# A change to a kernel

A Trainium2 kernel in Tile for eight cores. Each change is traced through the code before it is run; then its result is given, and at the end why.

## The inputs

From the reference program:

~~~python
D_MODEL = 1024
BATCH = 1
SEQ = 512
DEPTH = 2
HEAD_DIM = 64
N_HEADS = D_MODEL // HEAD_DIM
D_MIX = N_HEADS * HEAD_DIM
GLA_HEADS = N_HEADS // 4
NSA_HEADS = N_HEADS // 2
NSA_KV_HEADS = NSA_HEADS // 4
RET_HEADS = N_HEADS - GLA_HEADS - NSA_HEADS
GLA_W = GLA_HEADS * HEAD_DIM
NSA_W = NSA_HEADS * HEAD_DIM
NSA_KV_W = NSA_KV_HEADS * HEAD_DIM
RET_W = RET_HEADS * HEAD_DIM
GLA_LOWRANK = 16
GLA_TAU = 16.0
CHUNK = 64
CMP_LEN = 32
CMP_STRIDE = 16
CMP_HIDDEN = 128
SLC_LEN = 64
SLC_TOPK = 16
WINDOW = 512
Q_BLOCK = 128
ROPE_THETA = 10000.0
D_FF = 2816
FFN_HALF = 0.5
NORM_EPS = 1e-6
NEG_INF = -1e30
FORCED_SCORE = 1e4
N_ADA = 9
IN_SIZES = (GLA_W, GLA_W, GLA_W, GLA_W, GLA_LOWRANK,
            NSA_W, NSA_KV_W, NSA_KV_W, NSA_KV_W, NSA_KV_W, NSA_KV_W, NSA_KV_W, 3 * NSA_HEADS,
            RET_W, RET_W, RET_W, RET_W)
IN_W = sum(IN_SIZES)
IN_SPLITS = tuple(int(s) for s in np.cumsum(IN_SIZES)[:-1])
kernel_name = 'hybrid_gla_nsa_retnet_macaron_adaln'
def setup_float32(seed: int = 0) -> dict:
    key = jax.random.key(0)
    ks = jax.random.split(key, 23)
    f32 = jnp.float32
    def nrm(k, shape, scale):
        return jax.random.normal(k, shape, f32) * scale
    L, D = DEPTH, D_MODEL
    cmp_in = CMP_LEN * HEAD_DIM
    return {
        'x': nrm(ks[0], (BATCH, SEQ, D), 1.0),
        'c': nrm(ks[1], (BATCH, D), 1.0),
        'w_ada': nrm(ks[2], (L, D, N_ADA * D), 0.5 * D ** -0.5),
        'b_ada': nrm(ks[3], (L, N_ADA * D), 0.02),
        'norm_g': 1.0 + nrm(ks[4], (L, 3, D), 0.05),
        'ffn1_in': nrm(ks[5], (L, D, 2 * D_FF), D ** -0.5),
        'ffn1_out': nrm(ks[6], (L, D_FF, D), D_FF ** -0.5),
        'w_in': nrm(ks[7], (L, D, IN_W), D ** -0.5),
        'gla_a2': nrm(ks[8], (L, GLA_LOWRANK, GLA_W), GLA_LOWRANK ** -0.5),
        'gla_a_bias': nrm(ks[9], (L, GLA_W), 0.1),
        'gla_norm_g': 1.0 + nrm(ks[10], (L, HEAD_DIM), 0.05),
        'nsa_pe_k': nrm(ks[11], (L, CMP_LEN, HEAD_DIM), 0.1),
        'nsa_pe_v': nrm(ks[12], (L, CMP_LEN, HEAD_DIM), 0.1),
        'nsa_w1_k': nrm(ks[13], (L, cmp_in, CMP_HIDDEN), cmp_in ** -0.5),
        'nsa_w2_k': nrm(ks[14], (L, CMP_HIDDEN, HEAD_DIM), CMP_HIDDEN ** -0.5),
        'nsa_w1_v': nrm(ks[15], (L, cmp_in, CMP_HIDDEN), cmp_in ** -0.5),
        'nsa_w2_v': nrm(ks[16], (L, CMP_HIDDEN, HEAD_DIM), CMP_HIDDEN ** -0.5),
        'nsa_gate_bias': nrm(ks[17], (L, 3 * NSA_HEADS), 0.1),
        'ret_norm_g': 1.0 + nrm(ks[18], (L, HEAD_DIM), 0.05),
        'w_out': nrm(ks[19], (L, D_MIX, D), D_MIX ** -0.5),
        'ffn2_in': nrm(ks[20], (L, D, 2 * D_FF), D ** -0.5),
        'ffn2_out': nrm(ks[21], (L, D_FF, D), D_FF ** -0.5),
        'final_norm_g': 1.0 + nrm(ks[22], (D,), 0.05),
    }
def setup_float32(seed=0):
    import zlib
    import numpy as np
    out = dict(_drawn_inputs(seed))
    spreads = {}
    factors = {'gla_a_bias': 8.0,
     'gla_norm_g': 7.096,
     'nsa_pe_k': 8.0,
     'nsa_pe_v': 6.659,
     'nsa_w1_k': 3.261,
     'nsa_w2_k': 3.159,
     'nsa_gate_bias': 8.0,
     'ret_norm_g': 7.678}
    for name, (base, spread) in spreads.items():
        noise = np.random.default_rng([zlib.crc32(name.encode()), seed]).standard_normal(out[name].shape)
        drawn = base * np.exp(spread * noise) if base else spread * noise
        out[name] = jnp.asarray(drawn.astype(out[name].dtype))
    for name, factor in factors.items():
        out[name] = (out[name] * factor).astype(out[name].dtype)
    return out
def setup_inputs():
    return {k: jnp.asarray(v).astype(jnp.bfloat16) for k, v in setup_float32(0).items()}
~~~

## The kernel

This version passes the check below. Parts that the changes do not touch are left out, as marked.

~~~python
import math
import numpy as np
import ml_dtypes
import concourse.tile as tile
from concourse import bass, mybir
BF = mybir.dt.bfloat16
F32 = mybir.dt.float32
ACT = mybir.ActivationFunctionType
ALU = mybir.AluOpType
AX = mybir.AxisListType.X
G8 = [list(range(8))]
PSUM = bass.MemoryType.PSUM
L, D, T = 2, 1024, 512
DFF = 2816
FS = DFF // 8
NP = 2
TP = T // NP
TO = TP // 8
NQ = TP // 128
NCH = TP // 64
NEG = -1e30
PACE = 700.0
DEPTH_Q = 3
EPS = 1e-6
AXES = ("core_a", "core_b", "hbm")
def input_shard_spec():
    return {
        "w_ada": (None, AXES, None),
        "c": (None, AXES),
        "ffn1_out": (None, AXES, None),
        "ffn2_out": (None, AXES, None),
    }
# ... lines 33 to 47 left out
    one, zero = np.ones_like(c64), np.zeros_like(s64)
# ... lines 49 to 75 left out
def kernel(tc, ins, outs):
    nc = tc.nc
    V, S, GP, PE, SP = nc.vector, nc.scalar, nc.gpsimd, nc.tensor, nc.sync
    out = outs[0].rearrange("b t d -> (b t) d")
    x_in = ins["x"].rearrange("b t d -> (b t) d")
    LO, HI = slice(0, 64), slice(64, 128)
    from contextlib import ExitStack
    cn = {k: nc.inline_tensor(v, name="cst_" + k) for k, v in _consts().items()}
    with ExitStack() as es:
        E = es.enter_context
        cp = E(tc.sbuf_pool(name="const", bufs=1))
# ... lines 87 to 89 left out
        fm = E(tc.tile_pool(name="fm", bufs=2, space=PSUM))
        mm = E(tc.tile_pool(name="mm", bufs=2, space=PSUM))
        tpp = E(tc.tile_pool(name="tp", bufs=2, space=PSUM))
        acp = E(tc.tile_pool(name="ac", bufs=2, space=PSUM))
        last = [None]
        DEP = mybir.DependencyInfo(mybir.DependencyClass.Sync, mybir.DependencyReason.DATA)
        pe_ns = [0.0]
        def mmul(out_, pace=True, **k):
            last[0] = PE.matmul(out_, **k)
            n = 1
            for d_ in out_.shape[1:]:
                n *= d_
            if pace:
                pe_ns[0] += max(25.0, n * 0.52)
            if pace and pe_ns[0] > PACE and pacing[0]:
                pe_ns[0] = 0.0
                held = last[0]
                pump()
                last[0] = held
            return last[0]
        def warm(dst, n):
            for _ in range(n):
                PE.matmul(dst, lhsT=ones[:], rhs=idle[:], start=True, stop=True)
        K = tc.keep_in_program_order
        loads = []
        pacing = [False]
        gated = [False]
        issued = []
        def pump(n=1):
            for _ in range(n):
                while loads:
                    f = loads.pop(0)
                    i = f()
                    if len(issued) >= DEPTH_Q:
                        tc.add_manual_dep(i.ins, issued[-DEPTH_Q].ins.name, DEP, reason="bounded loads in flight")
                    if gated[0] and last[0] is not None:
                        tc.add_manual_dep(i.ins, last[0].ins.name, DEP, reason="load paced by the matmuls")
                    if not f.small:
                        issued.append(i)
                        break
        def flush(tag):
            while any(f.tag == tag for f in loads):
                pump()
        def queue(tag, out_fn, src, small=False):
            def f():
                return SP.dma_start(out=out_fn(), in_=src)
            f.tag = tag
            f.small = small
            loads.append(f)
        def psfm(shape):
            return fm.tile(shape, F32, name="psfm", tag="fm")
        def big(p, shape):
            return psfm(shape) if p else psmm(shape)
        def psmm(shape, dt=F32):
            return mm.tile(shape, dt, name="psmm", tag="mm")
        def pstp(shape, dt=BF):
            return tpp.tile(shape, dt, name="pstp", tag="tp")
        def psex(shape):
            return acp.tile(shape, F32, name="psex", tag="ac")
        def psac(shape, dt=F32):
            return acp.tile(shape, dt, name="psac", tag="ac")
        def ctile(name, shape, dt, src, eng=None):
            t = cp.tile(shape, dt, name=name)
            (eng or SP).dma_start(out=t[:], in_=src)
            return t
        S.preload_act_table_set("natural_log_exp_and_others")
        ada0 = [wp.tile([128, 9 * 128], BF, name="wada", tag="wada", bufs=8) for _ in range(2)]
        SP.dma_start(out=ada0[0][:], in_=ins["w_ada"][0, :, 0:1152])
        SP.dma_start(out=ada0[1][:, 0:896], in_=ins["w_ada"][0, :, 1152:2048])
        ccol = ctile("ccol", [128, 1], BF, ins["c"][0].unsqueeze(1), S)
        vs1 = cp.tile([128, 128], BF, name="vs1")
        vs2 = cp.tile([72, 128], BF, name="vs2")
        ba = ins["b_ada"].rearrange("l (r q) -> l r q", q=128)
        ident = ctile("ident", [128, 128], BF, cn["ident"][:, :], S)
        S.dma_start(out=vs1[0:72, :], in_=ba[0])
        S.dma_start(out=vs1[72:120, :], in_=ins["norm_g"].rearrange("l s (k q) -> (l s k) q", q=128))
        S.dma_start(out=vs1[120:128, :], in_=ins["final_norm_g"].rearrange("(k q) -> k q", q=128))
        S.dma_start(out=vs2[:, :], in_=ba[1])
        pid = SP.partition_id()
# ... lines 169 to 171 left out
        for p in range(NP):
            xr_ = ap.tile([TO, 1024], BF, name="xraw", tag="fs")
            SP.dma_start(out=xr_[:], in_=x_in[bass.ds(pid * TO + p * TP, TO), :])
            xraw.append(xr_)
        ADA = [(0, 0, 16), (0, 16, 48), (0, 48, 72), (1, 0, 72)]
        wada = {}
        def load_ada(i):
            l, a, b = ADA[i]
            for s0 in range(a, b, 9):
                s1 = min(b, s0 + 9)
                def alloc(i=i, s0=s0, s1=s1):
                    t = wp.tile([128, 9 * 128], BF, name="wada", tag="wada", bufs=8)
                    wada[(i, s0)] = t
                    return t[:, 0:(s1 - s0) * 128]
                queue(("ada", i), alloc, ins["w_ada"][l, :, s0 * 128:s1 * 128])
        wada[(0, 0)], wada[(0, 9)] = ada0
        win, wout = {}, {}
        def load_ffn(l, w):
            nm = ("ffn1", "ffn2")[w]
            src = ins[nm + "_in"][l].rearrange("(k p) n -> p k n", p=128)
            def win_alloc(h, k):
                if (l, w) not in win:
                    win[(l, w)] = wp.tile([128, 8, 2 * FS], BF, name="win", tag="win")
                return win[(l, w)][:, k:k + 2, h * FS:(h + 1) * FS]
            def wout_alloc(i, n):
                if (l, w) not in wout:
                    wout[(l, w)] = wp.tile([128, 3, 1024], BF, name="wout", tag="wout")
                return wout[(l, w)][0:n, i, :]
            tag = ("ffn", l, w)
            for h in range(2):
                for k in (0, 2, 4, 6):
                    queue(tag, lambda h=h, k=k: win_alloc(h, k), src[:, k:k + 2, bass.ds(pid * FS + h * DFF, FS)])
            for i, n in enumerate((128, 128, 96)):
                queue(tag, lambda i=i, n=n: wout_alloc(i, n), ins[nm + "_out"][l, i * 128:i * 128 + n, :])
        load_ffn(0, 0)
        pump(99)
        load_ada(1)
        pump(4)
        mw = {}
        def load_mix(l):
            src = ins["w_in"][l].rearrange("(k p) n -> p k n", p=128)
            lin = grp * 2344 + hh * 64
            tiles = {}
            mw[l] = tiles
            spec = {"wf": ([128, 8, 464], 2), "wv": ([128, 8, 259], 2), "w1": ([128, 32, 128], 1), "w2": ([128, 2, 64], 2),
                    "wo": ([128, 8, 1024], 1), "pe": ([32, 128], 2), "a2": ([80, 64], 2), "sv": ([128, 1], 2),
                    "gb": ([128, 3], 2), "ngr": ([128, 2, 64], 2)}
            def t(nm):
                if nm not in tiles:
                    tiles[nm] = wp.tile(spec[nm][0], BF, name=nm, tag=nm, bufs=spec[nm][1])
                return tiles[nm]
            def q(nm, view, s_):
                queue(("mix", l), lambda: view(t(nm)), s_, small=nm not in ("wf", "wv", "w1", "wo"))
            fc = [(1040 + pid * 64), lin, 1808 + grp * 64, lin + 256, 1552 + grp * 64, 1680 + grp * 64, 2064 + grp * 64]
            q("pe", lambda x: x[:, 0:64], ins["nsa_pe_k"][l])
            q("pe", lambda x: x[:, 64:128], ins["nsa_pe_v"][l])
            q("a2", lambda x: x[64:80], ins["gla_a2"][l][:, bass.ds(hh * 64, 64)])
            q("sv", lambda x: x[HI, 0:1], ins["gla_a_bias"][l, bass.ds(hh * 64, 64)].unsqueeze(1))
            q("ngr", lambda x: x[:, 0, :], ins["gla_norm_g"][l].partition_broadcast(128))
            q("ngr", lambda x: x[:, 1, :], ins["ret_norm_g"][l].partition_broadcast(128))
            q("gb", lambda x: x[:], ins["nsa_gate_bias"][l, bass.ds(pid * 3, 3)].partition_broadcast(128))
            q("w2", lambda x: x[:, 0, :], ins["nsa_w2_k"][l])
            q("w2", lambda x: x[:, 1, :], ins["nsa_w2_v"][l])
            q("wf", lambda x: x[:, :, 448:464], src[:, :, 1024:1040])
            for i, c0 in enumerate(fc):
                q("wf", lambda x, i=i: x[:, :, i * 64:(i + 1) * 64], src[:, :, bass.ds(c0, 64)])
            for i, c0 in enumerate([1936 + grp * 64, 2192 + grp * 64, lin + 512, lin + 768]):
                q("wv", lambda x, i=i: x[:, :, i * 64:(i + 1) * 64], src[:, :, bass.ds(c0, 64)])
            q("wv", lambda x: x[:, :, 256:259], src[:, :, bass.ds(2320 + pid * 3, 3)])
            for h in range(2):
                for nm, r in (("nsa_w1_k", LO), ("nsa_w1_v", HI)):
                    q("w1", lambda x, r=r, h=h: x[r, h * 16:h * 16 + 16],
                      ins[nm][l, h * 1024:h * 1024 + 1024, :].rearrange("(l d) n -> d l n", d=64))
            if l == 0:
                load_ada(2)
            w_out = ins["w_out"][l]
            for h in range(4):
                q("wo", lambda x, h=h: x[LO, 2 * h:2 * h + 2], w_out[256 + 128 * h:384 + 128 * h].rearrange("(r d) n -> d r n", d=64))
            for h in range(4):
                r0 = 128 * h if h < 2 else 768 + 128 * (h - 2)
                q("wo", lambda x, h=h: x[HI, 2 * h:2 * h + 2], w_out[r0:r0 + 128].rearrange("(r d) n -> d r n", d=64))
        def sigmoid(dst, src):
            S.activation(dst, src, ACT.Exp, scale=-1.0)
            S.activation(dst, dst, ACT.Ln, bias=1.0)
            S.activation(dst, dst, ACT.Exp, scale=-1.0)
        ones = cp.tile([128, 128], BF, name="ones")
        idle = cp.tile([128, 256], BF, name="idle")
        V.memset(idle[:], 0.0)
        epsc = cp.tile([128, 1], F32, name="epsc")
        V.memset(epsc[:], EPS)
        V.memset(ones[:], 1.0 / 1024)
        csil = cp.tile([128, 2], F32, name="csil")
        sigmoid(csil[:, 0:1], ccol[:])
        cs = cp.tile([128, 1], BF, name="cs")
        V.tensor_tensor(cs[:], csil[:, 0:1], ccol[:], op=ALU.mult)
        vsT = cp.tile([128, 200], F32, name="vsT")
        pt = pstp([128, 200])
        PE.transpose(pt[:, 0:128], vs1[:], ident[:])
        PE.transpose(pt[:, 128:200], vs2[:], ident[0:72, 0:72])
        V.tensor_copy(vsT[:], pt[:])
        bcol = {0: 0, 1: 128}
        gnorm = lambda l, s: vsT[:, 72 + l * 24 + s * 8: 72 + l * 24 + s * 8 + 8]
        fing = vsT[:, 120:128]
        mod = [cp.tile([128, 72], F32, name=f"mod{l}") for l in range(L)]
        Am = [cp.tile([128, 3, 8], F32, name=f"Am{l}") for l in range(L)]
        Gm = [cp.tile([128, 3, 8], F32, name=f"Gm{l}") for l in range(L)]
        marks = {}
        ORDER = mybir.DependencyInfo(mybir.DependencyClass.NoSync, mybir.DependencyReason.DATA)
        def order(inst, key):
            if key in marks:
                tc.add_manual_dep(inst.ins, marks[key].ins.name, ORDER, reason="issue order")
        def emit_ada(i):
            l, a, b = ADA[i]
            n = b - a
            flush(("ada", i))
            snd = cp.tile([128, n], F32, name=f"adas{i}")
            ps = psac([128, 72])
            for s0 in range(a, b, 9):
                t = wada[(i, s0)]
                for j in range(s0, min(b, s0 + 9)):
                    mi = PE.matmul(ps[:, j - a:j - a + 1], lhsT=t[:, (j - s0) * 128:(j - s0 + 1) * 128], rhs=cs[:], start=True, stop=True)
                    if i and j == a:
                        K(mi)
            cpi = V.tensor_copy(snd[:], ps[:, 0:n])
            if i:
                K(cpi)
            rcv = ap.tile([128, 8, 72], F32, name="adar", tag="adar", bufs=1)[:, :, 0:n]
            with tc.collective(replica_groups=G8, shared_outs=[rcv], sems=1, stream="ada") as cc:
                inc = cc.remote_dma_broadcast_einops(rcv, snd[:], remote_sem=cc.sems[0], repeat="R p f -> S p R f")
                cc.wait_inc(cc.sems[0], inc, acquire=[rcv])
            m = mod[l]
            V.tensor_reduce(m[:, a:b], rcv.rearrange("p r j -> p j r"), axis=AX, op=ALU.add)
            V.tensor_tensor(m[:, a:b], m[:, a:b], vsT[:, bcol[l] + a:bcol[l] + b], op=ALU.add)
            for s in range(3):
                if a <= (3 * s + 1) * 8 < b:
                    V.scalar_tensor_tensor(Am[l][:, s, :], m[:, (3 * s + 1) * 8:(3 * s + 2) * 8], 1.0, gnorm(l, s),
                                           op0=ALU.add, op1=ALU.mult)
                if a <= (3 * s + 2) * 8 < b:
                    marks[("ada", i)] = V.tensor_scalar(Gm[l][:, s, :], m[:, (3 * s + 2) * 8:(3 * s + 3) * 8], 1.0 if s == 1 else 0.5,
                                    None, op0=ALU.mult)
        shift = lambda l, s: mod[l][:, 3 * s * 8:3 * s * 8 + 8]
        xres = []
        for p in range(NP):
            xt = cp.tile([128, 8, TO], F32, name=f"xres{p}")
# ... lines 316 to 321 left out
        bc = lambda a: a.unsqueeze(2).to_broadcast([128, 8, TO])
        bk = lambda a: a.unsqueeze(1).to_broadcast([128, 8, TO])
        def rsqrt(v, shape, nm, scale=1.0):
            y = ap.tile(shape, F32, name=nm, tag=nm)
            S.activation(y[:], v, ACT.Ln, bias=epsc[0:shape[0]], scale=scale)
            S.activation(y[:], y[:], ACT.Exp, scale=-0.5)
            return y
        def rstd_of(p):
            sq = ap.tile([128, 8, TO], BF, name="sq", tag="sq")
            S.activation(sq[:], xres[p][:], ACT.Square)
            ps = psex([128, TO])
            for k in range(8):
                mmul(ps[:], lhsT=ones[:], rhs=sq[:, k, :], start=k == 0, stop=k == 7)
            return rsqrt(ps[:], [128, TO], "rs_")
        A, B = 0, 1
        def norm(l, s, p):
            xa = ap.tile([128, 8, TO], F32, name="xa", tag="xa")
            GP.tensor_tensor(xa[:], xres[p][:], bc(Am[l][:, s, :]), op=ALU.mult)
            r = rstd_of(p)
            V.tensor_tensor(xa[:], xa[:], bk(r[:]), op=ALU.mult)
            hs = ap.tile([128, 8, TO], BF, name="hs", tag="hs")
            V.tensor_tensor(hs[:], xa[:], bc(shift(l, s)), op=ALU.add)
            hg = ap.tile([128, 8, TP], BF, name=f"hg{p}", tag=f"hg{p}", bufs=1)
            with tc.collective(replica_groups=G8, shared_outs=[hg[:]], sems=1, stream=f"p{p}") as cc:
                inc = cc.remote_dma_broadcast_einops(hg[:], hs[:], remote_sem=cc.sems[0], repeat="R p k t -> S p k (R t)")
                cc.wait_inc(cc.sems[0], inc, acquire=[hg[:]])
            return hg
        v3 = lambda a: a.rearrange("p (r t) -> p r t", t=TO)
        def ffn(l, w, p, hg, behind=None, heat=0):
            s = 2 * w
            wi, wo = win[(l, w)], wout[(l, w)]
            act = ap.tile([128, 3, TP], BF, name="act", tag=f"act{p}")
# ... lines 354 to 356 left out
            for e, h, own in ((0, 0, 1), (1, 0, 1), (0, 1, 0), (1, 1, 1)):
                i0, m, n = parts[e]
                ps = big(p if own else 1 - p, [128, 2, TP])[0:n, 0:m, :]
                if e == 0 and h == 0:
                    warm(ps[:, 0, :], heat)
                for i in range(m):
                    c0 = h * FS + (i0 + i) * 128
                    for k in range(8):
                        mmul(ps[:, i, :], pace=h == 0 or not gated[0], lhsT=wi[:, k, c0:c0 + n], rhs=hg[:, k, :], start=k == 0, stop=k == 7)
                if h == 0:
                    th = ap.tile([128, 2, TP], F32, name="th", tag="th")[0:n, 0:m, :]
                    ths.append(th)
                    sigmoid(th, ps)
                    order(V.tensor_tensor(th, th, ps, op=ALU.mult), behind)
                else:
                    V.tensor_tensor(act[0:n, i0:i0 + m, :], ths[e], ps, op=ALU.mult)
                yield
            yss = [ap.tile([128, 8, 4, TO], BF, name="ys", tag=f"ys{h}") for h in range(2)]
            yrs = [ap.tile([128, 8, 4, TO], BF, name="yr", tag=f"yr{h}") for h in range(2)]
            fl = lambda a: a.rearrange("p r j t -> p r (j t)")
            def outp(ps, h, j2, j, i):
                n = sizes[i]
                mt = h * 4 + j2 * 2 + j
                mmul(ps[:, j, :], pace=not gated[0], lhsT=wo[0:n, i, mt * 128:(mt + 1) * 128], rhs=act[0:n, i, :], start=i == 0, stop=i == 2)
            def evac(ps, h, j2):
                S.copy(yss[h][:, :, j2 * 2:j2 * 2 + 2, :], ps[:].rearrange("p j (r t) -> p r j t", t=TO))
            incs = []
            pss = [big(q, [128, 2, TP]) for q in (1 - p, p)]
            for j2 in range(2):
                for i in range(2):
                    outp(pss[j2], 0, j2, 0, i)
            yield
            for j2 in range(2):
                outp(pss[j2], 0, j2, 0, 2)
                for i in range(3):
                    outp(pss[j2], 0, j2, 1, i)
                evac(pss[j2], 0, j2)
            yield
            with tc.collective(replica_groups=G8, shared_outs=[y[:] for y in yrs], sems=2, stream=f"p{p}") as cc:
                for h in range(2):
                    for j2 in range(2 * h):
                        ps = big((1 - p, p)[j2], [128, 2, TP])
                        for j in range(2):
                            for i in range(3):
                                outp(ps, 1, j2, j, i)
                        evac(ps, 1, j2)
                    incs.append(cc.remote_dma_broadcast_einops(fl(yrs[h][:]), fl(yss[h][:]), remote_sem=cc.sems[h], rearrange="R p S f -> S p R f"))
                for h in range(2):
                    cc.wait_inc(cc.sems[h], incs[h], acquire=[yrs[h][:]])
            yield
            for h in range(2):
                pa = psex([128, 4, TO])
                for r in range(8):
                    mmul(pa[:], pace=not gated[0], lhsT=ident[:], rhs=yrs[h][:, r, :, :], start=r == 0, stop=r == 7)
                update(l, s, p, pa, h * 4, 4)
            yield
        def update(l, s, p, ps, m0, n):
            u = ap.tile([128, 8, TO], F32, name="upd", tag="upd")
            V.tensor_tensor(u[:, 0:n, :], ps[:], Gm[l][:, s, m0:m0 + n].unsqueeze(2).to_broadcast([128, n, TO]), op=ALU.mult)
            V.tensor_tensor(xres[p][:, m0:m0 + n, :], xres[p][:, m0:m0 + n, :], u[:, 0:n, :], op=ALU.add)
        mc = {}
        def load_consts():
            def q(k, shape, dt, src):
                mc[k] = cp.tile(shape, dt, name=k)
                queue(("mix", 0), lambda: mc[k][:], src, small=True)
            for k in ("perm", "causal", "mask2"):
                q(k, [128, 128], BF, cn[k][:, :])
            for k in ("maskc", "validc"):
                q(k, [128, 4, 32], BF, cn[k][:, :, :])
            q("cos", [128, T], BF, cn["cos"][bass.ds(grp, 1), :, :].rearrange("o p t -> (o p) t"))
            q("sin", [128, T], BF, cn["sin"][bass.ds(grp, 1), :, :].rearrange("o p t -> (o p) t"))
            q("seg", [128, TP], F32, cn["seg"][:, :])
            q("vec", [128, 6], F32, cn["vec"][bass.ds(pid, 1), :, :].rearrange("o p t -> (o p) t"))
        mst = {}
        def compress_bias(l):
# ... lines 432 to 438 left out
            d["b0"] = pp.tile([128, 2], F32, name="b0")
            d["b0n"] = pp.tile([128, 2], F32, name="b0n")
# ... lines 441 to 443 left out
        def mix_setup(l):
            wf, wv, w1, w2, wo, pe, a2, sv, gb, ngr = (mw[l][k] for k in ("wf", "wv", "w1", "w2", "wo", "pe", "a2", "sv", "gb", "ngr"))
            d = {}
            d["ksl"] = pp.tile([128, T], BF, name="ksl")
            d["kw"] = pp.tile([64, T], BF, name="kw")
            d["kvc"] = pp.tile([128, T], BF, name="kvc")
            d["vall"] = pp.tile([128, 4, 192], BF, name="vall")
            d["sh"] = pp.tile([128, 2, 32], BF, name="sh")
            d["kcT"] = pp.tile([64, 32], BF, name="kcT")
            d["St"] = pp.tile([128, 9, 64], F32, name="St")
            V.memset(d["St"][HI, 0, :], 0.0)
            mst[l] = d
        def mix(l, p, hg):
# ... lines 457 to 460 left out
            ALLR = slice(0, 128)
            n0 = 0 if p == 0 else (p * TP) // 16 - 1
            n1 = ((p + 1) * TP) // 16 - 1
            NN, NC = n1 - n0, n1
            c64 = lambda a: a.rearrange("p (c i) -> p c i", i=64)
            b3 = lambda a: a.unsqueeze(2).to_broadcast([128, NQ, 64])
            ft = lambda nm: ap.tile([128, TP], F32, name=nm, tag=nm, bufs=2 if nm == "bb" else 1)
            bt = lambda nm: ap.tile([128, TP], BF, name=nm, tag=nm)
            nbig = [0]
            def wide(shape):
                nbig[0] += 1
                return big(nbig[0] % 2, shape)
            def proj(c0, n):
                ps = wide([128, TP])
                for k in range(8):
                    mmul(ps[0:n, :], lhsT=wf[:, k, c0:c0 + n], rhs=hg[:, k, :], start=k == 0, stop=k == 7)
                return ps
            def rot(raw, dst, rows):
                t1, t2 = bt("t1"), bt("t2")
                GP.tensor_tensor(t1[rows], raw[rows], mc["cos"][rows, sl], op=ALU.mult)
                V.tensor_tensor(t2[rows], raw[rows], mc["sin"][rows, sl], op=ALU.mult)
                pr = wide([128, TP])
                mmul(pr[rows], lhsT=mc["perm"][rows, rows], rhs=t2[rows, :], start=True, stop=False)
                mmul(pr[rows], lhsT=ident[rows, rows], rhs=t1[rows, :], start=False, stop=True)
                S.copy(dst, pr[rows])
            p2 = proj(384, 80)
            lrs = ap.tile([128, TP], BF, name="lrs", tag="lrs")
            S.copy(lrs[64:80], p2[64:80])
            raw2 = ap.tile([64, TP], BF, name="raw2", tag="raw2")
# ... lines 490 to 500 left out
            if p == A:
                d["ab"] = pp.tile([128, 1], F32, name="ab")
# ... lines 503 to 513 left out
            if p == A:
                pt = pstp([128, 32])
                K(PE.transpose(pt[:], pe[:], ident[0:32, 0:32]))
                d["peT"] = pp.tile([128, 32], BF, name="peT")
# ... lines 518 to 525 left out
            El = ap.tile([128, NCH], F32, name="El", tag="El")
# ... lines 527 to 529 left out
            gl = ap.tile([128, NQ, 67], F32, name="gl", tag="gl")
            sg = ap.tile([128, NQ, 67], F32, name="sg", tag="sg")
# ... lines 532 to 552 left out
            th = ap.tile([128, 2 * NN], F32, name="thc", tag="thc")
# ... lines 554 to 563 left out
            k2T = ap.tile([128, NQ, 64], BF, name="k2T", tag="k2T")
# ... lines 565 to 572 left out
            sums = ap.tile([128, NQ, 3], F32, name="sums", tag="sums")
            def scores(b, a, kk):
                gq = p * NQ + b
                bs = slice(b * 128, (b + 1) * 128)
                nk = gq + 1
                ps = big(p, [128, 512])
                if gq:
                    mmul(ps[:, 0:gq * 128], lhsT=rot0[LO, bs], rhs=kk[LO, 0:gq * 128], start=True, stop=True)
                mmul(ps[:, gq * 128:nk * 128], lhsT=rot0[LO, bs], rhs=kk[LO, gq * 128:nk * 128], start=True, stop=False)
                mmul(ps[:, gq * 128:nk * 128], lhsT=ident[:], rhs=mc["causal"][:], start=False, stop=True)
                nm = ap.tile([128, 1], F32, name="nm", tag="nm", bufs=4)
                V.tensor_reduce(nm[:], ps[:, 0:nk * 128], axis=AX, op=ALU.max, negate=True)
                pr = ap.tile([128, 256 * (p + 1)], BF, name="pr", tag=f"pr{p}", bufs=4)
                S.activation(pr[:, 0:nk * 128], ps[:, 0:nk * 128], ACT.Exp, bias=nm[:], accum_out=sums[:, b, 1 + a:2 + a])
                return pr
            def flip(b, a, pr, pT):
                nk = p * NQ + b + 1
                ptp = pstp([128, 512], F32)
                for k in range(nk):
                    ks_ = slice(k * 128, (k + 1) * 128)
                    mmul(ptp[:, ks_], lhsT=pr[:, ks_], rhs=dg[:, b, 1 + a, :], start=True, stop=True)
                if a:
                    S.copy(pT[:, a, 0:nk * 128], ptp[:, 0:nk * 128])
                else:
                    V.tensor_copy(pT[:, a, 0:nk * 128], ptp[:, 0:nk * 128])
            prs = {}
            prs[0, 0] = scores(0, 0, ksl)
            prs[0, 1] = scores(0, 1, kw)
            pk_ = pstp([64, NN], F32)
            mmul(pk_[:], lhsT=w2[:, 0, :], rhs=sh[:, 0, n0:n1], start=True, stop=True)
            S.copy(kcT[:, n0:n1], pk_[:])
            pv_ = pstp([32, 64], F32)
            mmul(pv_[0:NC], lhsT=sh[:, 1, 0:NC], rhs=w2[:, 1, :], start=True, stop=True)
            vcs = ap.tile([32, 64], BF, name="vcs", tag="vcs")
# ... lines 607 to 611 left out
            for b in range(NQ):
                bs = slice(b * 128, (b + 1) * 128)
                mmul(psc[:, b, 0:NC], lhsT=raw0[LO, bs], rhs=kcT[:, 0:NC], start=True, stop=False)
                mmul(psc[:, b, 0:NC], lhsT=ident[:], rhs=mc["maskc"][:, p * NQ + b, 0:NC], start=False, stop=True)
            mxc = ap.tile([128, NQ], F32, name="mxc", tag="mxc")
            V.tensor_reduce(mxc[:], psc[:, :, 0:NC], axis=AX, op=ALU.max)
            dc = ap.tile([128, NQ, 32], F32, name="dc", tag="dc")
            V.tensor_tensor(dc[:, :, 0:NC], psc[:, :, 0:NC], mxc[:].unsqueeze(2).to_broadcast([128, NQ, NC]), op=ALU.subtract)
            S.activation(dc[:, :, 0:NC], dc[:, :, 0:NC], ACT.Exp)
            ec = ap.tile([128, NQ, 32], BF, name="ec", tag="ec")
            V.tensor_tensor(ec[:, :, 0:NC], dc[:, :, 0:NC], mc["validc"][:, p * NQ:(p + 1) * NQ, 0:NC], op=ALU.mult)
            V.tensor_reduce(mxc[:], ec[:, :, 0:NC], axis=AX, op=ALU.add)
            V.tensor_scalar(sums[:, :, 0], mxc[:], 1e-30, None, op0=ALU.max)
            prs[1, 1] = scores(1, 1, kw)
            cf = ap.tile([128, NQ, 3], F32, name="cf", tag="cf")
            V.reciprocal(cf[:], sums[:])
            V.tensor_tensor(cf[:], sg[:, :, 64:67], cf[:], op=ALU.mult)
            dg = ap.tile([128, NQ, 3, 128], BF, name="dg", tag="dg")
            for b in range(NQ):
                for a in range(3):
                    V.tensor_scalar(dg[:, b, a, :], ident[:], cf[:, b, a:a + 1], None, op0=ALU.mult)
            pTs = {b: ap.tile([128, 2, 512], BF, name="pT", tag="pT") for b in range(NQ)}
            pkv = [psac([128, NQ, 64]) for _ in range(2)]
            for c in range(NCH):
                rows = slice((c % 2) * 64, (c % 2) * 64 + 64)
                mmul(pkv[c % 2][HI, c // 2, :], lhsT=k2T[rows, c // 2, :], rhs=vall[rows, p * NQ + c // 2, 128:192],
                     start=True, stop=True)
            c0 = p * NCH
            for c in range(NCH):
                V.scalar_tensor_tensor(St[HI, c0 + c + 1, :], St[HI, c0 + c, :], El[HI, c:c + 1],
                                       pkv[c % 2][HI, c // 2, :], op0=ALU.mult, op1=ALU.add)
            Sb = ap.tile([128, NCH, 64], BF, name="Sb", tag="Sb")
            S.copy(Sb[HI], St[HI, c0:c0 + NCH, :])
            yield
            po = big(p, [128, NQ, 64])
            for b in range(NQ):
                bs = slice(b * 128, (b + 1) * 128)
                mmul(po[:, b, :], lhsT=at[:, bs], rhs=vall[:, p * NQ + b, 128:192], start=True, stop=False)
                for c in (2 * b, 2 * b + 1):
                    rw = slice((c % 2) * 64, (c % 2) * 64 + 64)
                    mmul(po[rw, b, :], lhsT=qd[HI, c * 64:(c + 1) * 64], rhs=Sb[HI, c, :], start=False, stop=True)
            mean = ap.tile([128, NQ], F32, name="mean", tag="mean")
            V.tensor_reduce(mean[:], po[:], axis=AX, op=ALU.add)
            V.tensor_scalar(mean[:], mean[:], mc["vec"][:, 1:2], None, op0=ALU.mult)
            oc = ap.tile([128, NQ, 64], F32, name="oc", tag="oc")
# ... lines 657 to 659 left out
            if p == A:
                ng = pp.tile([128, 64], F32, name="ng")
# ... lines 662 to 664 left out
            GP.tensor_tensor(sg[:, :, 0:64], sg[:, :, 0:64], d["ng"][:].unsqueeze(1).to_broadcast([128, NQ, 64]), op=ALU.mult)
            GP.tensor_tensor(sg[:, :, 0:64], sg[:, :, 0:64], gl[:, :, 0:64], op=ALU.mult)
            sqo = ap.tile([128, NQ, 64], F32, name="sqo", tag="sqo")
            S.activation(sqo[:], oc[:], ACT.Square)
            var = ap.tile([128, NQ], F32, name="varo", tag="varo")
            V.tensor_reduce(var[:], sqo[:], axis=AX, op=ALU.add)
            rso = rsqrt(var[:], [128, NQ], "ro_", scale=1.0 / 64)
            V.tensor_tensor(oc[:], oc[:], b3(rso[:]), op=ALU.mult)
            ocat = ap.tile([128, NQ, 64], BF, name="ocat", tag="ocat")
            V.tensor_tensor(ocat[:], oc[:], sg[:, :, 0:64], op=ALU.mult)
            yield
            pct = pstp([32, NQ, 128], F32)
            for b in range(NQ):
                mmul(pct[0:NC, b, :], lhsT=ec[:, b, 0:NC], rhs=dg[:, b, 0, :], start=True, stop=True)
            ecT = ap.tile([32, NQ, 128], BF, name="ecT", tag="ecT")
            S.copy(ecT[0:NC], pct[0:NC])
            flip(1, 0, prs[1, 0], pTs[1])
            flip(1, 1, prs[1, 1], pTs[1])
            yield
            pm = psac([128, TP])
            for b in range(NQ):
                bs = slice(b * 128, (b + 1) * 128)
                nk = p * NQ + b + 1
                mmul(pm[LO, bs], lhsT=vcs[0:NC], rhs=ecT[0:NC, b, :], start=True, stop=False)
                for a in range(2):
                    for k in range(nk):
                        mmul(pm[LO, bs], lhsT=vall[:, k, a * 64:(a + 1) * 64], rhs=pTs[b][:, a, k * 128:(k + 1) * 128],
                             start=False, stop=a == 1 and k == nk - 1)
            for b in range(NQ):
                mmul(pm[HI, b * 128:(b + 1) * 128], lhsT=ocat[:, b, :], rhs=ident[:], start=True, stop=True)
            omix = bt("omix")
            S.copy(omix[:], pm[:])
            orx = ap.tile([128, 8, TO], BF, name="orx", tag="orx")
            with tc.collective(replica_groups=G8, shared_outs=[orx[:]], sems=1, stream=f"p{p}") as cc:
                inc = cc.remote_dma_broadcast_einops(orx[:], v3(omix[:]), remote_sem=cc.sems[0], rearrange="R p S f -> S p R f")
                cc.wait_inc(cc.sems[0], inc, acquire=[orx[:]])
            yield
            py = big(p, [128, 8, TO])
            warm(py[:].rearrange("p m t -> p (m t)"), 0)
            for mt in range(8):
                for r in range(8):
                    mmul(py[:, mt, :], pace=not gated[0], lhsT=wo[:, r, mt * 128:(mt + 1) * 128], rhs=orx[:, r, :], start=r == 0, stop=r == 7)
            update(l, 1, p, py, 0, 8)
            yield
        def final(p):
            xb = ap.tile([128, 8, TO], BF, name="xb", tag="hs")
            V.tensor_tensor(xb[:], xres[p][:], bc(fing), op=ALU.mult)
            sq = ap.tile([128, 8, TO], BF, name="sq", tag="sq")
            S.activation(sq[:], xres[p][:], ACT.Square)
            ps = psex([TO, 1])
            for k in range(8):
                mmul(ps[:], lhsT=sq[:, k, :], rhs=ones[:, 0:1], start=k == 0, stop=k == 7)
            r = rsqrt(ps[:], [TO, 1], "rf_")
            pt = pstp([TO, 1024])
            for k in range(8):
                PE.transpose(pt[:, k * 128:(k + 1) * 128], xb[:, k, :], ident[:])
            fst = ap.tile([TO, 1024], BF, name="fs", tag="fs")
            fs = [fst[:, h * 512:(h + 1) * 512] for h in range(2)]
            V.tensor_scalar(fs[0], pt[:, 0:512], r[:], None, op0=ALU.mult)
            S.activation(fs[1], pt[:, 512:1024], ACT.Copy, scale=r[:])
            if p == A:
                both = wp.tile([TO, 2, 8, 512], BF, name="fg", tag="wo", bufs=1)
                fg = [both[:, h] for h in range(2)]
            else:
                fg = [wp.tile([TO, 8, 512], BF, name="fg", tag="win")[:] for h in range(2)]
            with tc.collective(replica_groups=G8, shared_outs=fg, sems=2, stream=f"p{p}") as cc:
                incs = [cc.remote_dma_broadcast_einops(fg[h], fs[h], remote_sem=cc.sems[h], repeat="R p f -> S p R f") for h in range(2)]
                for h in range(2):
                    cc.wait_inc(cc.sems[h], incs[h], acquire=[fg[h]])
            for h in range(2):
                SP.dma_start(out=out[p * TP:(p + 1) * TP, h * 512:(h + 1) * 512].rearrange("(r t) d -> t r d", t=TO), in_=fg[h])
        hg = [None] * NP
        def step(g, n=1):
            for _ in range(n):
                next(g)
        load_consts()
        load_mix(0)
        load_ffn(0, 1)
        hg[A] = norm(0, 0, A)
        hg[B] = norm(0, 0, B)
        pacing[0] = True
        with tc.manual_schedule(engines={mybir.EngineType.PE}):
            fB = None
            for l in range(L):
                fA = ffn(l, 0, A, hg[A], heat=14 if l == 0 else 0)
                if l == 0:
                    step(fA, 4)
                    emit_ada(1)
                else:
                    step(fA, 2)
                    step(fB)
                    step(fA)
                    hg[B] = norm(l, 0, B)
                    step(fA)
                step(fA, 3)
                fB = ffn(l, 0, B, hg[B], behind=("ada", 1) if l == 0 else None)
                step(fB, 2)
# ... lines 762 to 766 left out
                if l == 0:
                    load_ada(3)
                    load_ffn(1, 0)
                gated[0] = True
                mix_setup(l)
                mA = mix(l, A, hg[A])
                step(mA, 2)
                step(fB)
                step(mA, 2)
                hg[B] = norm(l, 1, B)
                step(mA, 4)
                mB = mix(l, B, hg[B])
                step(mB)
                if l == 0:
                    emit_ada(2)
                step(mA)
                step(mB, 2)
                step(mA)
                step(mB)
                step(mA)
                step(mB, 3)
                step(mA)
                step(mB)
                hg[A] = norm(l, 2, A)
                step(mB)
                flush(("ffn", l, 1))
                step(mB)
                fA = ffn(l, 1, A, hg[A], heat=0)
                step(fA)
                step(mB)
                step(fA, 2)
                step(mB)
                step(fA, 2)
                hg[B] = norm(l, 2, B)
                step(fA, 2)
                if l == 0:
                    load_mix(1)
# ... lines 804 to 818 left out
~~~

## The check

Each version is built for the chip and then run in the instruction-level simulator with its race detector on. The run must end, and the outputs must be finite and agree with the reference within bounds. A version can fail by a data race, a semaphore race, a deadlock, NaN or inf, wrong values, a read of memory that it has not written, or a refusal by the build. The simulator fills memory that was never written with NaN and refuses most reads of bytes that still belong to an earlier tile. Tile gives a tile its slot at its first write; tiles of one tag take their slots in the order in which the code first writes them, while other ready work may be reordered; a deadlock over slots is found when the kernel is built. The race detector takes semaphore waits and drains, with what follows from them, as order. Queue order serves between TensorE's matmuls and transposes, except in the row-tile case below; on another engine it does not order a compute instruction's write after an earlier compute instruction's read, whatever the distance. It also counts as data races, when nothing orders them, two engines on one PSUM bank and 32-partition quadrant, reads included; two matmuls from different row tiles of one tiling mode into one bank and quadrant; and two Pool instructions in which different Q7 cores both read or both write the same 16 partitions, the cores being counted from each operand's start partition. A wait on an engine's compute instruction covers its earlier compute instructions. Most reads of SBUF or PSUM bytes last written under another tensor's name are refused, padding included.

## Change 1, to the kernel above

~~~diff
--- before.py
+++ after.py
@@ -107,9 +107,9 @@
                 pump()
                 last[0] = held
             return last[0]
-        def warm(dst, n):
+        def warm(dst, n, src):
             for _ in range(n):
-                PE.matmul(dst, lhsT=ones[:], rhs=idle[:], start=True, stop=True)
+                PE.matmul(dst, lhsT=ones[:], rhs=src, start=True, stop=True)
         K = tc.keep_in_program_order
         loads = []
         pacing = [False]
@@ -152,11 +152,11 @@
             t = cp.tile(shape, dt, name=name)
             (eng or SP).dma_start(out=t[:], in_=src)
             return t
+        ccol = ctile("ccol", [128, 1], BF, ins["c"][0].unsqueeze(1), S)
         S.preload_act_table_set("natural_log_exp_and_others")
         ada0 = [wp.tile([128, 9 * 128], BF, name="wada", tag="wada", bufs=8) for _ in range(2)]
         SP.dma_start(out=ada0[0][:], in_=ins["w_ada"][0, :, 0:1152])
         SP.dma_start(out=ada0[1][:, 0:896], in_=ins["w_ada"][0, :, 1152:2048])
-        ccol = ctile("ccol", [128, 1], BF, ins["c"][0].unsqueeze(1), S)
         vs1 = cp.tile([128, 128], BF, name="vs1")
         vs2 = cp.tile([72, 128], BF, name="vs2")
         ba = ins["b_ada"].rearrange("l (r q) -> l r q", q=128)
@@ -204,9 +204,7 @@
             for i, n in enumerate((128, 128, 96)):
                 queue(tag, lambda i=i, n=n: wout_alloc(i, n), ins[nm + "_out"][l, i * 128:i * 128 + n, :])
         load_ffn(0, 0)
-        pump(99)
-        load_ada(1)
-        pump(4)
+        pump(2)
         mw = {}
         def load_mix(l):
             src = ins["w_in"][l].rearrange("(k p) n -> p k n", p=128)
@@ -255,8 +253,6 @@
             S.activation(dst, dst, ACT.Ln, bias=1.0)
             S.activation(dst, dst, ACT.Exp, scale=-1.0)
         ones = cp.tile([128, 128], BF, name="ones")
-        idle = cp.tile([128, 256], BF, name="idle")
-        V.memset(idle[:], 0.0)
         epsc = cp.tile([128, 1], F32, name="epsc")
         V.memset(epsc[:], EPS)
         V.memset(ones[:], 1.0 / 1024)
@@ -293,6 +289,10 @@
                     if i and j == a:
                         K(mi)
             cpi = V.tensor_copy(snd[:], ps[:, 0:n])
+            if i == 0:
+                gated[0], last[0] = True, cpi
+                pump(2)
+                gated[0] = False
             if i:
                 K(cpi)
             rcv = ap.tile([128, 8, 72], F32, name="adar", tag="adar", bufs=1)[:, :, 0:n]
@@ -334,20 +334,28 @@
                 mmul(ps[:], lhsT=ones[:], rhs=sq[:, k, :], start=k == 0, stop=k == 7)
             return rsqrt(ps[:], [128, TO], "rs_")
         A, B = 0, 1
+        sent = {}
+        first = []
         def norm(l, s, p):
             xa = ap.tile([128, 8, TO], F32, name="xa", tag="xa")
-            GP.tensor_tensor(xa[:], xres[p][:], bc(Am[l][:, s, :]), op=ALU.mult)
-            r = rstd_of(p)
-            V.tensor_tensor(xa[:], xa[:], bk(r[:]), op=ALU.mult)
+            if (l, s) == (0, 0):
+                r = rstd_of(p)
+                GP.tensor_tensor(xa[:], xres[p][:], bk(r[:]), op=ALU.mult)
+                V.tensor_tensor(xa[:], xa[:], bc(Am[l][:, s, :]), op=ALU.mult)
+            else:
+                GP.tensor_tensor(xa[:], xres[p][:], bc(Am[l][:, s, :]), op=ALU.mult)
+                r = rstd_of(p)
+                V.tensor_tensor(xa[:], xa[:], bk(r[:]), op=ALU.mult)
             hs = ap.tile([128, 8, TO], BF, name="hs", tag="hs")
-            V.tensor_tensor(hs[:], xa[:], bc(shift(l, s)), op=ALU.add)
+            first.append(V.tensor_tensor(hs[:], xa[:], bc(shift(l, s)), op=ALU.add))
+            sent[p] = hs
             hg = ap.tile([128, 8, TP], BF, name=f"hg{p}", tag=f"hg{p}", bufs=1)
             with tc.collective(replica_groups=G8, shared_outs=[hg[:]], sems=1, stream=f"p{p}") as cc:
                 inc = cc.remote_dma_broadcast_einops(hg[:], hs[:], remote_sem=cc.sems[0], repeat="R p k t -> S p k (R t)")
                 cc.wait_inc(cc.sems[0], inc, acquire=[hg[:]])
             return hg
         v3 = lambda a: a.rearrange("p (r t) -> p r t", t=TO)
-        def ffn(l, w, p, hg, behind=None, heat=0):
+        def ffn(l, w, p, hg, behind=None, heat=6):
             s = 2 * w
             wi, wo = win[(l, w)], wout[(l, w)]
             act = ap.tile([128, 3, TP], BF, name="act", tag=f"act{p}")
@@ -358,7 +366,7 @@
                 i0, m, n = parts[e]
                 ps = big(p if own else 1 - p, [128, 2, TP])[0:n, 0:m, :]
                 if e == 0 and h == 0:
-                    warm(ps[:, 0, :], heat)
+                    warm(ps[:, 0, :], heat, sent[p][:].rearrange("p k t -> p (k t)"))
                 for i in range(m):
                     c0 = h * FS + (i0 + i) * 128
                     for k in range(8):
@@ -381,10 +389,10 @@
             def evac(ps, h, j2):
                 S.copy(yss[h][:, :, j2 * 2:j2 * 2 + 2, :], ps[:].rearrange("p j (r t) -> p r j t", t=TO))
             incs = []
-            pss = [big(q, [128, 2, TP]) for q in (1 - p, p)]
-            for j2 in range(2):
+            pss = [big(q, [128, 2, TP]) for q in (1 - p, p, 1 - p)]
+            for g in range(3):
                 for i in range(2):
-                    outp(pss[j2], 0, j2, 0, i)
+                    outp(pss[g], g // 2, g % 2, 0, i)
             yield
             for j2 in range(2):
                 outp(pss[j2], 0, j2, 0, 2)
@@ -395,10 +403,11 @@
             with tc.collective(replica_groups=G8, shared_outs=[y[:] for y in yrs], sems=2, stream=f"p{p}") as cc:
                 for h in range(2):
                     for j2 in range(2 * h):
-                        ps = big((1 - p, p)[j2], [128, 2, TP])
+                        ps = big(p, [128, 2, TP]) if j2 else pss[2]
                         for j in range(2):
                             for i in range(3):
-                                outp(ps, 1, j2, j, i)
+                                if j2 or j or i == 2:
+                                    outp(ps, 1, j2, j, i)
                         evac(ps, 1, j2)
                     incs.append(cc.remote_dma_broadcast_einops(fl(yrs[h][:]), fl(yss[h][:]), remote_sem=cc.sems[h], rearrange="R p S f -> S p R f"))
                 for h in range(2):
@@ -590,7 +599,7 @@
                 ptp = pstp([128, 512], F32)
                 for k in range(nk):
                     ks_ = slice(k * 128, (k + 1) * 128)
-                    mmul(ptp[:, ks_], lhsT=pr[:, ks_], rhs=dg[:, b, 1 + a, :], start=True, stop=True)
+                    mmul(ptp[:, ks_], lhsT=pr[:, ks_], rhs=dg[:, b, a, :], start=True, stop=True)
                 if a:
                     S.copy(pT[:, a, 0:nk * 128], ptp[:, 0:nk * 128])
                 else:
@@ -622,24 +631,27 @@
             V.tensor_tensor(ec[:, :, 0:NC], dc[:, :, 0:NC], mc["validc"][:, p * NQ:(p + 1) * NQ, 0:NC], op=ALU.mult)
             V.tensor_reduce(mxc[:], ec[:, :, 0:NC], axis=AX, op=ALU.add)
             V.tensor_scalar(sums[:, :, 0], mxc[:], 1e-30, None, op0=ALU.max)
+            yield
             prs[1, 1] = scores(1, 1, kw)
             cf = ap.tile([128, NQ, 3], F32, name="cf", tag="cf")
             V.reciprocal(cf[:], sums[:])
             V.tensor_tensor(cf[:], sg[:, :, 64:67], cf[:], op=ALU.mult)
-            dg = ap.tile([128, NQ, 3, 128], BF, name="dg", tag="dg")
+            dg = ap.tile([128, NQ, 2, 128], BF, name="dg", tag="dg")
             for b in range(NQ):
-                for a in range(3):
-                    V.tensor_scalar(dg[:, b, a, :], ident[:], cf[:, b, a:a + 1], None, op0=ALU.mult)
+                for a in range(2):
+                    V.tensor_scalar(dg[:, b, a, :], ident[:], cf[:, b, 1 + a:2 + a], None, op0=ALU.mult)
+            ecs = ap.tile([128, NQ, 32], BF, name="ecs", tag="ecs")
+            V.tensor_tensor(ecs[:, :, 0:NC], ec[:, :, 0:NC], cf[:, :, 0:1].to_broadcast([128, NQ, NC]), op=ALU.mult)
             pTs = {b: ap.tile([128, 2, 512], BF, name="pT", tag="pT") for b in range(NQ)}
-            pkv = [psac([128, NQ, 64]) for _ in range(2)]
+            pkv = psac([128, NCH, 64])
             for c in range(NCH):
                 rows = slice((c % 2) * 64, (c % 2) * 64 + 64)
-                mmul(pkv[c % 2][HI, c // 2, :], lhsT=k2T[rows, c // 2, :], rhs=vall[rows, p * NQ + c // 2, 128:192],
+                mmul(pkv[HI, c, :], lhsT=k2T[rows, c // 2, :], rhs=vall[rows, p * NQ + c // 2, 128:192],
                      start=True, stop=True)
             c0 = p * NCH
             for c in range(NCH):
                 V.scalar_tensor_tensor(St[HI, c0 + c + 1, :], St[HI, c0 + c, :], El[HI, c:c + 1],
-                                       pkv[c % 2][HI, c // 2, :], op0=ALU.mult, op1=ALU.add)
+                                       pkv[HI, c, :], op0=ALU.mult, op1=ALU.add)
             Sb = ap.tile([128, NCH, 64], BF, name="Sb", tag="Sb")
             S.copy(Sb[HI], St[HI, c0:c0 + NCH, :])
             yield
@@ -673,9 +685,9 @@
             ocat = ap.tile([128, NQ, 64], BF, name="ocat", tag="ocat")
             V.tensor_tensor(ocat[:], oc[:], sg[:, :, 0:64], op=ALU.mult)
             yield
-            pct = pstp([32, NQ, 128], F32)
+            pct = pstp([32, NQ, 128])
             for b in range(NQ):
-                mmul(pct[0:NC, b, :], lhsT=ec[:, b, 0:NC], rhs=dg[:, b, 0, :], start=True, stop=True)
+                PE.transpose(pct[0:NC, b, :], ecs[:, b, 0:NC], ident[:])
             ecT = ap.tile([32, NQ, 128], BF, name="ecT", tag="ecT")
             S.copy(ecT[0:NC], pct[0:NC])
             flip(1, 0, prs[1, 0], pTs[1])
@@ -700,7 +712,6 @@
                 cc.wait_inc(cc.sems[0], inc, acquire=[orx[:]])
             yield
             py = big(p, [128, 8, TO])
-            warm(py[:].rearrange("p m t -> p (m t)"), 0)
             for mt in range(8):
                 for r in range(8):
                     mmul(py[:, mt, :], pace=not gated[0], lhsT=wo[:, r, mt * 128:(mt + 1) * 128], rhs=orx[:, r, :], start=r == 0, stop=r == 7)
@@ -708,20 +719,22 @@
             yield
         def final(p):
             xb = ap.tile([128, 8, TO], BF, name="xb", tag="hs")
-            V.tensor_tensor(xb[:], xres[p][:], bc(fing), op=ALU.mult)
             sq = ap.tile([128, 8, TO], BF, name="sq", tag="sq")
-            S.activation(sq[:], xres[p][:], ACT.Square)
+            pt = [pstp([TO, 512]) for h in range(2)]
+            for h in range(2):
+                hs_ = slice(h * 4, h * 4 + 4)
+                V.tensor_tensor(xb[:, hs_, :], xres[p][:, hs_, :], fing[:, hs_].unsqueeze(2).to_broadcast([128, 4, TO]), op=ALU.mult)
+                S.activation(sq[:, hs_, :], xres[p][:, hs_, :], ACT.Square)
             ps = psex([TO, 1])
             for k in range(8):
                 mmul(ps[:], lhsT=sq[:, k, :], rhs=ones[:, 0:1], start=k == 0, stop=k == 7)
             r = rsqrt(ps[:], [TO, 1], "rf_")
-            pt = pstp([TO, 1024])
             for k in range(8):
-                PE.transpose(pt[:, k * 128:(k + 1) * 128], xb[:, k, :], ident[:])
+                PE.transpose(pt[k // 4][:, (k % 4) * 128:(k % 4 + 1) * 128], xb[:, k, :], ident[:])
             fst = ap.tile([TO, 1024], BF, name="fs", tag="fs")
             fs = [fst[:, h * 512:(h + 1) * 512] for h in range(2)]
-            V.tensor_scalar(fs[0], pt[:, 0:512], r[:], None, op0=ALU.mult)
-            S.activation(fs[1], pt[:, 512:1024], ACT.Copy, scale=r[:])
+            V.tensor_scalar(fs[0], pt[0][:], r[:], None, op0=ALU.mult)
+            S.activation(fs[1], pt[1][:], ACT.Copy, scale=r[:])
             if p == A:
                 both = wp.tile([TO, 2, 8, 512], BF, name="fg", tag="wo", bufs=1)
                 fg = [both[:, h] for h in range(2)]
@@ -737,16 +750,22 @@
         def step(g, n=1):
             for _ in range(n):
                 next(g)
+        load_ada(1)
         load_consts()
         load_mix(0)
         load_ffn(0, 1)
         hg[A] = norm(0, 0, A)
+        gated[0], last[0] = True, first[0]
+        pump(4)
+        gated[0] = False
         hg[B] = norm(0, 0, B)
+        flush(("ffn", 0, 0))
+        pump(4)
         pacing[0] = True
         with tc.manual_schedule(engines={mybir.EngineType.PE}):
             fB = None
             for l in range(L):
-                fA = ffn(l, 0, A, hg[A], heat=14 if l == 0 else 0)
+                fA = ffn(l, 0, A, hg[A], heat=9 if l == 0 else 0)
                 if l == 0:
                     step(fA, 4)
                     emit_ada(1)
@@ -774,7 +793,7 @@
                 step(fB)
                 step(mA, 2)
                 hg[B] = norm(l, 1, B)
-                step(mA, 4)
+                step(mA, 5)
                 mB = mix(l, B, hg[B])
                 step(mB)
                 if l == 0:
@@ -788,10 +807,10 @@
                 step(mA)
                 step(mB)
                 hg[A] = norm(l, 2, A)
-                step(mB)
+                step(mB, 2)
                 flush(("ffn", l, 1))
                 step(mB)
-                fA = ffn(l, 1, A, hg[A], heat=0)
+                fA = ffn(l, 1, A, hg[A], heat=6)
                 step(fA)
                 step(mB)
                 step(fA, 2)
~~~

### Trace

1. Hunks in order.
 - `warm` takes a moving operand `src`; `idle` and its memset go.
 - `ccol` load moves ahead of the table preload on the Activation queue.
 - `pump(99); load_ada(1); pump(4)` becomes `pump(2)`. `emit_ada(0)` pumps 2 loads gated on `cpi`.
 - `norm` gains `sent`, `first` and a swapped multiply order for (0, 0). `ffn` default heat is 6 and reads `sent[p]`.
 - `pss` has three tiles, pools 1-p, p, 1-p; the last h=1 loop reuses `pss[2]`.
 - `flip` indexes `dg[:, b, a, :]`; `dg` shrinks to 2 diagonals; `ecs` is new; a yield is added.
 - `pkv` goes from two `psac` tiles to one `[128, NCH, 64]`.
 - `pct` becomes a bf16 transpose target. The zero-count `warm` in `mix` goes.
 - `final` uses two `pstp([TO, 512])` tiles and half-width multiplies.
 - The driver moves `load_ada(1)`, adds gated pumps and a flush, changes heats and step counts.

2. Does `warm` have legal operands? `sent[p][:].rearrange("p k t -> p (k t)")` is 8 × 32 = 256 columns of bf16 on 128 partitions. `ps[:, 0, :]` is TP = 256 fp32 columns, half a bank; its count for e = 0 comes from `parts`, partly left out, while `ones` supplies 128 stationary columns and `warm` keeps that operand. The bytes of `hs` come from `first.append(V.tensor_tensor(hs[:], ...))` before the broadcast. The first real matmul there has `start=k == 0`, so warm results are overwritten. The `hs` tag's count lies with `ap`, whose definition is left out; in layer 0 the A and B tiles are both pending until their `warm` calls, which two slots would serve. No fault shows.

3. Do the moved loads still arrive? `load_ffn(0, 0)` queues 8 input and 3 output loads, 11. `pump(2)` leaves 9, the pump inside `emit_ada(0)` leaves 7, `pump(4)` leaves 3, and `flush(("ffn", 0, 0))` takes those 3. ADA part 1 covers 16 to 48 in nines: 16, 25, 34, 43, so 4 loads, taken by the next `pump(4)`. `wada` then has 2 + 4 = 6 tiles of 8. `win[(0, 0)]` and `wout[(0, 0)]` exist before `ffn(0, 0, A, ...)` advances.

4. Can a gated load form a cycle? The load waits for `cpi`, which waits for matmuls on `ada0`, loaded earlier on the same queue. The second gate waits for `first[0]`, the `hs` addition, which needs `Am` and `xres` but none of the loads gated on it. The filling of `xres` is left out. The printed dependencies have no back edge.

5. Is (0, 0) `norm` the same arithmetic? x·r·A + shift against x·A·r + shift: equal apart from fp32 rounding. GpSimd reads `xres` and `r`, both SBUF; `r` is the SBUF tile `y` from `rsqrt`, so no PSUM operand reaches Pool.

6. Three `pss` tiles. For g = 0, 1, 2 the call is `outp(pss[g], g // 2, g % 2, 0, i)`: (h, j2) = (0,0), (0,1), (1,0), i = 0, 1. Later, `pss[2]` receives `j=0, i=2` because of `if j2 or j or i == 2`, then j = 1 with i = 0, 1, 2. Does the start at j = 1 spoil j = 0 in that bank? The j = 0 group has ended by then, so cleared bits cost nothing. For p = 0, pool `fm` holds `pss[0]` and `pss[2]`, both slots. Does another user take a third slot while `pss[2]` is open? In the printed second FFN, the fifth step of `fA` is followed by `norm(l, 2, B)`, which uses `psex` from `acp`. Then two steps drain `pss[0]` and `pss[2]`. The steps of the first `fB` are partly left out. No printed line closes a loop over slots.

7. `dg`. Column a holds diag of `cf[:, b, 1 + a]`, and `flip` uses `dg[:, b, a, :]`, formerly `1 + a`. a = 0 gives 1 and a = 1 gives 2, matching the sums columns. The compressed branch now scales `ec` by `cf[:, :, 0:1]` into `ecs[:, :, 0:NC]`, then transposes exactly those columns: NC = 15 for p = 0, 31 for p = 1. The transpose output is bf16 like its input, 128 contiguous elements per b at byte offsets 0 and 256, so each pair fills an aligned word. `S.copy(ecT[0:NC], pct[0:NC])` reads only written rows.

8. `pkv`. NCH = 256 / 64 = 4. The merged tile is 4 × 64 × 4 = 1024 bytes, one PSUM bank. The loop runs:
 c = 0: `rows` = 0:64, output `pkv[64:128, 0, :]`;
 c = 1: `rows` = 64:128, output `pkv[64:128, 1, :]`;
 c = 2: rows 0:64, slot 2;
 c = 3: rows 64:128, slot 3.
 Each stationary operand `k2T[rows, c // 2, :]` is 64 × 64, so contraction is 64 rows and output 64 columns at partition 64. All four have the same tiling mode and column tile; the row tile alternates 0, 64, 0, 64. Before, `pkv[c % 2]` gave each parity its own tile, hence its own bank.

9. Does anything order c = 0 against c = 1? The calls are consecutive on TensorE. `mmul` may call `pump`, which adds only a DMA on the SP queue and nothing for PE to wait on. VectorE reads `pkv` only in the next loop, after all four. The columns are disjoint, but that does not save it: the Trainium skill's PSUM page says different row tiles cannot access one bank at the same time, that software must synchronise them, and that two TensorE writes from different row tiles of one tiling mode into one bank × quadrant raise the collision error. Queue order between them does not suffice, and the Tile layer puts no wait between two TensorE writes to one tensor, hence its advice of one PSUM tile per row tile. Quadrants 2 and 3 of one bank are therefore met by both row tiles with no semaphore between. The suspicion holds at c = 1, and for every pair after it.

10. Is the neighbouring `po` loop a second case? `at` uses 128 rows, a different mode, and both `qd[HI, ...]` matmuls use row tile 64 only. `pm` takes `vcs[0:NC]` against 128-row operands, different modes also. These do not add a same-mode pair.

11. Step counts: the added yield in `mix` precedes `scores(1, 1, kw)`. `step(mA, 4)` becomes 5 and one `step(mB)` becomes 2, one each, so later phases line up.

12. `final`: each `pt` tile is [32, 512] bf16, 1024 bytes. Index `pt[k // 4]` with `(k % 4) * 128` covers k = 0..3 and 4..7. `fing[:, hs_]` is a 4-column slice broadcast to 32. Both halves of `xb` and `sq` are written before the matmuls read them. Nothing here fails.

13. Weighing. The loads, the `dg` re-indexing, the three-tile pipeline and the transposes trace through. The merged `pkv` bank is hit on every schedule, in the first `mix` of layer 0, because PE order is fixed and c = 0 and c = 1 are adjacent. No build refusal or slot cycle appears in the printed lines before it. The forecast is a data race in PSUM between TensorE row tiles.

Verdict before the run: it fails with a data race (chance of passing: 4 in 100).

### Result

The version failed with a data race.

~~~text
concourse.bass_interp.WorkerRaceCondition: Worker process crashed during simulation: 1 (exit code 1), 2 (exit code 1), 3 (exit code 1), 4 (exit code 1), 5 (exit code 1), 6 (exit code 1), 7 (exit code 1), 8 (exit code 1)
Worker 1 raised bass_rust.PsumBankConflict: PSUM bank conflict (core 0): PE WRITE(psac_1097) and the earlier PE WRITE(psac_1097) both use PSUM bank 6, partitions 64-95, and nothing orders them: the earlier instruction is PE instruction #988 and engine PE is only synchronized with PE instructions through #972. PSUM collision: two Tensor Engine matmuls from different row tiles (stationary operands at SBUF partitions 0 and 64, tiling mode 64x64) write the same PSUM bank quadrant (partitions 64-127 and 64-127) without ordering. The PE array runs different row tiles of one tiling mode concurrently; [cut]
Prior Instruction I-1098 :  PE Matmult out=[dt.float32@psac_1097_set+16384:[[256, 64], [1, 64]]] in=[dt.bfloat16@vall_676_set+128:[[768, 64], [1, 64]], dt.bfloat16@k2T_1021_set:[[128, 64], [1, 64]]] start_tensor_calc=True stop_tensor_calc=True tile_size=(64, 64) tile_position=(0, 64) ldweights=False  layer=timed_kernel
Current Instruction I-1099 :  PE Matmult out=[dt.float32@psac_1097_set+16448:[[256, 64], [1, 64]]] in=[dt.bfloat16@vall_676_set+49280:[[768, 64], [1, 64]], dt.bfloat16@k2T_1021_set+8192:[[128, 64], [1, 64]]] start_tensor_calc=True stop_tensor_calc=True tile_size=(64, 64) tile_position=(64, 64) ldweights=False  layer=timed_kernel
Prior Instruction Traceback:
File "kernel.py", line 796, in kernel
step(mA, 5)
File "kernel.py", line 752, in step
next(g)
File "kernel.py", line 649, in mix
mmul(pkv[HI, c, :], lhsT=k2T[rows, c // 2, :], rhs=vall[rows, p * NQ + c // 2, 128:192],
~~~

## Trying a fix

Steps 8 and 9 found this: instructions I-1098 and I-1099 are the c = 0 and c = 1 writes to `psac_1097`, bank 6, at tile positions (0, 64) and (64, 64). A repair can give each row tile its own bank.

~~~diff
--- before.py
+++ after.py
@@ -644,13 +644,13 @@
             V.tensor_tensor(ecs[:, :, 0:NC], ec[:, :, 0:NC], cf[:, :, 0:1].to_broadcast([128, NQ, NC]), op=ALU.mult)
             pTs = {b: ap.tile([128, 2, 512], BF, name="pT", tag="pT") for b in range(NQ)}
-            pkv = psac([128, NCH, 64])
+            pkv = [psac([128, NQ, 64]) for _ in range(2)]
             for c in range(NCH):
                 rows = slice((c % 2) * 64, (c % 2) * 64 + 64)
-                mmul(pkv[HI, c, :], lhsT=k2T[rows, c // 2, :], rhs=vall[rows, p * NQ + c // 2, 128:192],
+                mmul(pkv[c % 2][HI, c // 2, :], lhsT=k2T[rows, c // 2, :], rhs=vall[rows, p * NQ + c // 2, 128:192],
                      start=True, stop=True)
             c0 = p * NCH
             for c in range(NCH):
                 V.scalar_tensor_tensor(St[HI, c0 + c + 1, :], St[HI, c0 + c, :], El[HI, c:c + 1],
-                                       pkv[HI, c, :], op0=ALU.mult, op1=ALU.add)
+                                       pkv[c % 2][HI, c // 2, :], op0=ALU.mult, op1=ALU.add)
             Sb = ap.tile([128, NCH, 64], BF, name="Sb", tag="Sb")
             S.copy(Sb[HI], St[HI, c0:c0 + NCH, :])
~~~

Each parity writes its own live `psac` tile, so rows 0:64 and 64:128 never share a bank. The pair takes both slots of `acp`, as in the passing kernel; no printed line leaves another tile of that pool undrained at this point, and the PSUM total is unchanged. The rest of the change built, but the simulation stopped in the first mix, so a later race or a wrong value could still show. Chance of passing: 86 in 100.

The patched version passed the check.

The run confirms that giving each row tile its own tile cures the fault, and that the rest of change 1 passes beside it; the patched version was not run on a chip. No order is added. It gives up the single `pkv` tile and its spare `acp` slot. No printed line shows a second such place.

## Why change 1 failed

The rule that decides the case is on the Trainium skill's PSUM page: two row tiles of one tiling mode may not write one bank and quadrant together, disjoint columns or not, and software must order them. Before the change, the list of two `psac` tiles indexed by `c % 2` protected these lines. A chip would be harmed: the page records error 1004, or silently wrong sums at 1 or 2 columns; each matmul here writes 64 columns.

The trace in hindsight. The forecast was right. Steps 8 and 9 decided it, and the message confirms them. Steps 2, 4 and 6 rested partly on left-out lines. The patched version keeps the rest of change 1, so the doubts on `warm`, the gated loads, `pss` and `final` are settled for the simulator.

To carry over. When a change merges PSUM tiles, list the stationary operand's start partition for each matmul that writes the merged tile; two row tiles of one tiling mode that write one bank and quadrant with only queue order between them can collide, even on disjoint columns.
